# A change to a kernel

A Trainium2 kernel in raw Bass. Each change is traced through the code before it is run; then its result is given, and at the end why.

## The inputs

From the reference program:

~~~python
D_MODEL = 1024
BATCH = 1
SEQ = 1024
DEPTH = 1
DEC_BATCH = 8
DEC_SEQ = 4
PAST_LEN = 1024
PAGE_SIZE = 128
N_BRANCH = 4
BR_WIDTH = D_MODEL // 4
CHUNK = 128
A_GROUPS = 4
A_GDIM = BR_WIDTH // A_GROUPS
SC_WIDTH = 3
CF_WIDTH = 31
SB_HEADS = 4
SB_HDIM = BR_WIDTH // SB_HEADS
SB_BIAS_INIT = -6.0
Q_BLOCK = 128
D_FF = 2816
FFN_CONV = 3
PLE_DIM = 256
EPS = 1e-6
A_COLS = 2 * BR_WIDTH
B_COLS = 3 * BR_WIDTH
C_COLS = 2 * BR_WIDTH
D_COLS = 3 * BR_WIDTH
G_COLS = N_BRANCH * D_MODEL
IN_COLS = A_COLS + B_COLS + C_COLS + D_COLS + G_COLS
SPLITS = (A_COLS, A_COLS + B_COLS, A_COLS + B_COLS + C_COLS, A_COLS + B_COLS + C_COLS + D_COLS)
kernel_name = "hybrid_gated_branch_decoder_step"
~~~

The reference program's inputs, by name, type and shape:

~~~text
x_prompt: float32 [1, 1024, 1024]
x_sample: float32 [8, 4, 1024]
p_prompt: float32 [1, 1, 1024, 256]
p_sample: float32 [1, 8, 4, 256]
cache_k: float32 [1, 80, 128, 4, 64]
cache_v: float32 [1, 80, 128, 4, 64]
page_table: int32 [8, 8]
state_conv_b: float32 [1, 8, 2, 256]
state_conv_c: float32 [1, 8, 30, 256]
state_ffn_conv: float32 [1, 8, 2, 5632]
g_mix: float32 [1, 1024]
w_in: float32 [1, 1024, 6656]
ln_v_g: float32 [1, 256]
ln_v_b: float32 [1, 256]
w_sp: float32 [1, 4, 128, 128]
b_sp: float32 [1, 4, 128]
conv_b_w: float32 [1, 3, 256]
conv_c_w: float32 [1, 31, 256]
ln_c_g: float32 [1, 256]
ln_c_b: float32 [1, 256]
sb_bias: float32 [1, 4]
w_br: float32 [1, 4, 256, 1024]
w_o: float32 [1, 1024, 1024]
g_ffn: float32 [1, 1024]
w_up: float32 [1, 1024, 5632]
ffn_conv_w: float32 [1, 3, 5632]
w_down: float32 [1, 2816, 1024]
g_ple: float32 [1, 1024]
w_ple_gate: float32 [1, 1024, 1024]
w_ple: float32 [1, 256, 1024]
g_final: float32 [1024]
~~~

## The kernel

This version passes the check below. Parts that the changes do not touch are left out, as marked.

~~~python
from contextlib import ExitStack
import numpy as np
import concourse.bass as bass
from concourse import mybir
F32 = mybir.dt.float32
F32R = mybir.dt.float32r
I32 = mybir.dt.int32
ALU = mybir.AluOpType
ACT = mybir.ActivationFunctionType
P = 128
D_MODEL = 1024
KT = D_MODEL // P
TP = 1024
NB, TS = 8, 4
NS = NB * TS
T = TP + NS
CH = T // 3
NCH = 3
PC = TP - 2 * CH
W = 256
HEADS, HD = 4, 64
# ... lines 22 to 26 left out
N_PAGES, PAGE = 8, 128
N_PHYS = 80
EPS = 1e-6
N_MIX = 20
N_GATE = 32
QC = 512
NEG = -1.0e30
CW = 31
# ... lines 35 to 44 left out
def hybrid_layer(nc, d):
    units = units_of_prompt()
    NU = len(units)
    STEPS = NU + 1 + N_PAGES
    ctx = ExitStack()
    with ctx:
        def sem(name):
            return ctx.enter_context(nc.semaphore(name))
        base = 16512
        def at(name, shape, dt, offset):
            size = int(np.prod(shape[1:])) * 4
            assert offset % 32 == 0 and base + offset + size <= 229344, (name, offset, size)
            return nc.alloc_sbuf_tensor_at(name, shape, dt, offset=base + offset)
        w_raw = at("w_raw", [P, 2, 1280], F32, 0)
        w_hi = at("w_hi", [P, 2, 1280], F32R, 10240)
        w_lo = at("w_lo", [P, 2, 1280], F32R, 20480)
        h_hi = at("h_hi", [P, KT, T], F32R, 30720)
        h_lo = at("h_lo", [P, KT, T], F32R, 64512)
        C0 = 98304
# ... lines 64 to 70 left out
        M0 = C0 + 9088
        X = at("X", [P, KT, T], F32, M0)
        Q0 = M0 + 33792
# ... lines 74 to 77 left out
        one_col = small[:, 110:111]
        conv_b_w = small[:, 41:47]
        conv_c_w = small[:, 47:47 + 2 * CW]
        q = at("q", [P, 2, T], F32, M0)
# ... lines 82 to 87 stand in the diff
        spl = at("softplus", [P, 3, QC], F32, Q0 + 21504)
# ... lines 89 to 101 stand in the diff
        qbd = at("qbd", [P, 2, NB, 2, TS], F32, A0 + 3584)
# ... lines 103 to 121 stand in the diff
        acc = at("conv_sum", [P, LC - CW + 1], F32, Q0 + 27680)
        cv = at("cv", [P, 2, T], F32, Q0 + 8608)
        csq = at("csq", [P, 2, CH], F32, Q0 + 27680)
        cstd = at("cstd", [P, CH], F32, Q0 + 27680 + 2816)
        slots = at("slots", [P, 2, 2, 2, T], F32R, Q0 + 32896)
# ... lines 127 to 144 left out
        ps = ctx.enter_context(nc.psum_tensor("ps", [P, 8, 512], F32))
        w_in = [sem("w_in0"), sem("w_in1")]
        w_high = sem("w_high")
        w_split = sem("w_split")
# ... lines 149 to 153 left out
        a_full = sem("a_full")
        a_read = sem("a_read")
# ... lines 156 to 160 left out
        n_std = sem("n_std")
        n_t = sem("n_t")
        n_hi = sem("n_hi")
# ... lines 164 to 170 stand in the diff
        later_full, t_ready = sem("later_full"), sem("t_ready")
        a_ready, pv_done = sem("a_ready"), sem("pv_done")
        o_read = sem("o_read")
        kp_in = [sem(f"kp_in{g}") for g in range(2)]
        vp_in = sem("vp_in")
        states_in = sem("states_in")
# ... lines 177 to 183 left out
        va_stat, va_std, va_done = sem("va_stat"), sem("va_std"), sem("va_done")
        mix_full, mix_read = sem("mix_full"), sem("mix_read")
        tables_masked = sem("tables_masked")
        pads_ready = sem("pads_ready")
# ... lines 188 to 198 left out
        phases = [("w_mix", 0, N_MIX, 1024), ("w_gate", 0, N_GATE, 1280), ("w_o", 0, KT, 1024)]
# ... lines 200 to 204 left out
        first_tile = []
        n_tiles = 0
        for _, _, n, _ in phases:
# ... lines 208 to 211 left out
        for name, _, n, _ in phases:
# ... lines 213 to 219 left out
        def tokens(c):
            return slice(c * CH, (c + 1) * CH)
# ... lines 222 to 224 left out
        def sample_states(buf, pad):
            a = pad + TP
            return buf[:, a:a + NB * (pad + TS)].rearrange("p (b t) -> p b t", b=NB)[:, :, :pad]
# ... lines 228 to 246 left out
        def offset(i):
            _, qc, kb = units[i]
            return max(0, kb * P - qc * QC)
        def width(i):
            return slice(offset(i), QC) if i < NU else slice(0, P)
# ... lines 252 to 255 left out
        def is_last(i):
            return units[i][2] == 0 if i < NU else i == STEPS - 1
        def on_diagonal(i):
            return units[i][2] * P >= units[i][1] * QC if i < NU else i == NU
# ... lines 260 to 270 stand in the diff
            return sum(1 for j in range(min(i, STEPS)) if is_last(j))
        def pages(engine, g, cache, ring, landed):
            page = N_PAGES - 1 - g
            for b in range(NB):
                phys = engine.value_load(ptab[0:1, b * N_PAGES + page:b * N_PAGES + page + 1],
                                         min_val=0, max_val=N_PHYS - 1)
                src = d[cache][bass.ds(phys, 1)].rearrange("a p n -> p (a n)")
                engine.dma_start(ring[:, b, :], src).then_inc(landed, 16)
        block = ctx.enter_context(nc.Block())
        @block.sync
        def _(sp):
            def weights(ph, p0=0, p1=None):
                name, t0, n, cols = phases[ph]
                b = first_tile[ph]
                p1 = n // 2 if p1 is None else p1
# ... lines 286 to 289 left out
                with sp.Fori(p0, p1) as p:
                    for j in range(2):
                        sp.wait_ge(w_split, p * 2 + (b + j - 1))
                        one(p, j)
            sp.dma_start(X[:, :, tokens(0)], d["x"][0]).then_inc(x_in[0], 16)
            for name, dst in (("small", small), ("mean1024", mean1024), ("mean256", mean256),
                              ("ident", ident), ("ffn_w", ffn_w), ("ffn_state", ffn_state)):
                sp.dma_start(dst[:], d[name]).then_inc(consts_in, 16)
            for j in range(2):
                sp.dma_start(X[:, :, tokens(1 + j)], d["x"][1 + j]).then_inc(x_in[1 + j], 16)
                sp.dma_start(w_raw[:, j, 0:1024], d["w_mix"][j]).then_inc(w_in[j], 16)
            for name, dst in (("tri", tri), ("comp", comp), ("causal", causal), ("own", own),
# ... lines 302 to 334 stand in the diff
            sp.wait_ge(g_used, 3 * 24)
            for p in range(13, 16):
                weights(1, p, p + 1)
                for m in range(3 * (p - 13), min(KT, 3 * (p - 12))):
                    sp.dma_start(x_again[:, m, :].rearrange("p (c n) -> p c n", c=NCH),
                                 d["x"][:, :, m, :].rearrange("c p n -> p c n")).then_inc(x2_in, 16)
            for ph in range(2, PLE):
                weights(ph)
                if ph == UP[-1]:
                    sp.wait_ge(d_read, 3 * d_tiles(DOWN[-1]))
                    for t in range(2):
                        sp.dma_start(p_in[t][:], d["p"][:, t, :]).then_inc(p_land, 16)
            weights(PLE)
            for c in range(NCH):
                for h in range(2):
                    sp.wait_ge(n_t, 24 * 3 + 8 * c + 4 * h + 4)
                    t = slice(4 * h, 4 * h + 4)
                    sp.dma_start(d["y"][t, :, tokens(c)].rearrange("t p n -> p t n"),
                                 X[:, t, tokens(c)]).then_inc(out_y, 16)
            sp.wait_ge(out_y, 16 * 6)
        @block.gpsimd
        def _(pool):
            def lows(n, c):
                nt = norm_bufs[n][3]
                for t in range(KT):
                    if t in DVE_LOWS:
                        continue
                    i = 8 * (NCH * n + c) + t
# ... lines 363 to 379 stand in the diff
                            s, first = done_with[ph - 1]
                            pool.wait_ge(s, 3 * (first + phases[ph - 1][2] - 1 + j))
                        one(0, j)
                        if norm is not None:
# ... lines 384 to 386 left out
                s, first = done_with[ph]
                with pool.Fori(p0, p1) as p:
                    for j in range(2):
                        pool.wait_ge(s, p * 6 + 3 * (first + j - 1))
# ... lines 391 to 401 stand in the diff
                               ).then_inc(tables_masked, 1)
# ... lines 403 to 409 stand in the diff
        def _(pe):
            def product(j, blocks, rhs_hi, rhs_lo, out, full):
                last = 3 * len(blocks) - 1
                m = 0
                for i, b in enumerate(blocks):
                    wh = w_hi[:, j, b * P:(b + 1) * P]
                    wl = w_lo[:, j, b * P:(b + 1) * P]
                    for w_, r_ in ((wh, rhs_hi(i)), (wh, rhs_lo(i)), (wl, rhs_hi(i))):
                        mm = pe.matmul(out, w_, r_, start=(m == 0), stop=(m == last))
                        m += 1
                mm.then_inc(full, 1)
            def norm_sum(n, c):
                m = NCH * n + c
                pe.wait_ge(n_add, adds(n, 8 * c + 7 if n == 0 else 21 + c))
                if m >= 2:
# ... lines 425 to 431 stand in the diff
                            norm_sum(0, c1)
                    if c == 0:
                        pe.wait_ge(w_split, p * 2 + (b + j + 1))
                    if norm is not None:
                        for t in (6, 7):
                            pe.wait_ge(*lows_done(KT * (NCH * norm + c) + t))
                    if norm != 0:
# ... lines 439 to 446 stand in the diff
                        pe.wait_ge(d_read, dn * 3 + (c - 2))
                    if first is not None:
                        first(c)
                    product(j, blocks, lambda i: rhs_hi(i, c), lambda i: rhs_lo(i, c),
                            ps[:, 3 + c, 0:CH], d_full)
# ... lines 452 to 455 left out
            def transpose(src, n, bank):
                blk = n % 9
                w_ = P if blk < 8 else NS
                if n >= 2:
                    pe.wait_ge(tr_read, n - 1)
                for t in range(2):
                    mm = pe.transpose(ps[0:w_, bank, t * P:(t + 1) * P],
                                      src[:, t, blk * P:blk * P + w_], ident[:])
                mm.then_inc(tr_full, 1)
# ... lines 465 to 473 left out
            def scores(i):
                if i >= NU:
                    pe.wait_ge(z_read, i)
                elif i >= 2:
                    pe.wait_ge(z_read, i - 1)
                bank = z_bank(i)
                if i < NU:
# ... lines 481 to 484 left out
                    mm = pe.matmul(ps[:, bank, width(i)], k[r, h // 2, kc], q[r, h // 2, qs],
                                   start=True, stop=True)
                elif i == NU:
                    pe.wait_ge(qk_ready, 2)
                    for hp in range(2):
# ... lines 490 to 506 stand in the diff
                pe.wait_ge(sp_ready, i + 1)
                n = keys(i)
                if i < NU:
                    out = ps[:, chain_bank(i), width(i)]
                    pe.matmul(out, tri_r[:], spl_hi[:, i % 3, width(i)], start=is_first(i),
                              stop=False, skip_group_check=True)
                    pe.matmul(out, tri_r[:], spl_lo[:, i % 3, width(i)], start=False,
                              stop=is_last(i), skip_group_check=True).then_inc(later_full, 1)
                    return
                pe.matmul(ps[:, chain_bank(i), width(i)], tri[0:n, :], bufs(i)[2][0:n, width(i)],
                          start=is_first(i), stop=is_last(i), skip_group_check=True
                          ).then_inc(later_full, 1)
            def rest(i):
                pe.wait_ge(t_ready, i + 1)
                if i < NU and not is_last(i):
                    for part in (spl_hi, spl_lo):
                        pe.matmul(ps[:, chain_bank(i), width(i)], comp_r[:],
                                  part[:, i % 3, width(i)], start=False, stop=False,
                                  skip_group_check=True)
                elif not is_last(i):
                    n = keys(i)
                    pe.matmul(ps[:, chain_bank(i), width(i)], comp[0:n, :],
                              bufs(i)[2][0:n, width(i)], start=False, stop=False,
                              skip_group_check=True)
            def values(i):
                pe.wait_ge(a_ready, i + 1)
                if is_first(i) and chains_before(i):
                    pe.wait_ge(o_read, chains_before(i))
                if i < NU:
                    h, qc, kb = units[i]
                    r = HD * (h % 2)
                    mm = pe.matmul(ps[r:r + HD, 7, width(i)], vT[:, kb, h * HD:(h + 1) * HD],
                                   av[:, i % 3, width(i)], start=is_first(i), stop=is_last(i),
                                   skip_group_check=True)
# ... lines 541 to 578 stand in the diff
                    pe.wait_ge(tables_masked, 2)
                if m >= 2:
                    pe.wait_ge(mix_read, m - 1)
                if m < 4:
                    t, half = m // 2, m % 2
                    for c4 in range(4):
                        for g in range(2):
                            f = (2 * t + g) * 64
                            mm = pe.matmul(ps[64 * g:64 * g + 64, 4 + 2 * half,
# ... lines 588 to 590 left out
                else:
                    for t in range(2):
                        for g in range(2):
                            f = (2 * t + g) * 64
                            mm = pe.matmul(ps[64 * g:64 * g + 64, 4, t * NS:(t + 1) * NS],
# ... lines 596 to 611 stand in the diff
            pe.wait_ge(z_read, STEPS)
            def norm_of_c(m):
                if m >= 2 * NCH:
                    return
                c = m // 2
                if m % 2 == 0:
                    pe.wait_ge(c_conv, 2)
                    for t in range(2):
                        mm = pe.matmul(ps[:, 6, 0:CH], mean256[:], cv[:, t, tokens(c)],
                                       start=(t == 0), stop=(t == 1))
                    mm.then_inc(c_mean, 1)
                else:
                    pe.wait_ge(c_sq, c + 1)
                    for t in range(2):
                        mm = pe.matmul(ps[:, 7, 0:CH], mean256[:], csq[:, t, :],
# ... lines 627 to 716 left out
        def _(act):
# ... lines 718 to 735 left out
            def squares_and_norm(n, ph):
# ... lines 737 to 745 left out
                highs(n, 0)
                squares_of_tile(n, p, 1, d_read, count, (2,))
# ... lines 748 to 771 stand in the diff
                for t in range(KT):
                    i = KT * c + t
                    square(0, i, i % 3, X[:, t, tokens(c)])
            act.preload_act_table_set("sqrt_and_others")
# ... lines 776 to 788 left out
            def softplus_part(i):
                w, n = width(i), keys(i)
                z, out = bufs(i)[0][0:n, w], bufs(i)[1][0:n, w]
                act.wait_ge(z_read, i + 1)
                if i >= 2:
                    act.wait_ge(sp_high if i < NU else sp_ready, i - 1)
                act.activation(out, z, ACT.Abs).then_inc(lch, 1)
                act.wait_ge(lch, 2 * i + 1)
                act.activation(out, out, ACT.Exp, scale=-1.0).then_inc(lch, 1)
                act.wait_ge(lch, 2 * i + 2)
                act.activation(out, out, ACT.Ln, bias=one_col[0:n]).then_inc(l_ready, 1)
            def weights_of(i):
                w, n = width(i), keys(i)
                act.wait_ge(t_ready, i + 1)
                if i >= 3:
                    act.wait_ge(pv_done, i - 2)
                act.activation(bufs(i)[3][0:n, w], bufs(i)[0][0:n, w], ACT.Exp
                               ).then_inc(a_ready, 1)
            act.preload_act_table_set("natural_log_exp_and_others")
            for i in range(-2, NU + 2):
                if i >= 2:
# ... lines 810 to 843 stand in the diff
                act.wait_ge(prod_done, t + 1)
                act.dma_start(d["b_last"][t], last_cols(pb[:, t, :], 2)).then_inc(out_state, 16)
            for t in range(2):
                act.wait_ge(prod_done, t + 3)
                act.dma_start(d["c_last"][t], last_cols(pcv[:, t, :], CW - 1)
# ... lines 849 to 934 left out
        def _(dve):
            chain = [0]
            def link(ins):
                ins.then_inc(dch, 1)
                chain[0] = chain[0] + 1
                dve.wait_ge(dch, chain[0])
# ... lines 941 to 1026 left out
            for hp in range(2):
                dve.wait_ge(a_read, 3 * (hp + 1))
                for h2 in range(2):
                    r = slice(64 * h2, 64 * h2 + 64)
                    ins = dve.tensor_copy(qbd[r, hp, :, h2, :], as_samples(q[r, hp, TP:T]))
            ins.then_inc(qk_ready, 1)
# ... lines 1033 to 1040 stand in the diff
            def biased(i):
                w, n = width(i), keys(i)
                dve.wait_ge(z_full, i + 1)
                if 5 <= i < NU:
                    dve.wait_ge(a_ready, i - 4)
                elif i >= NU:
                    dve.wait_ge(a_ready, i - 3)
# ... lines 1048 to 1055 left out
            def exponent(i):
                w, n = width(i), keys(i)
                dve.wait_ge(later_full, i + 1)
                z = bufs(i)[0][0:n, w]
                bank = 3 + units[i][0] % 2 if i < NU else 3
                dve.wait_ge(z_read, i + 1)
                ins = dve.tensor_tensor(z, z, ps[0:n, bank, w], ALU.subtract)
                if on_diagonal(i):
                    link(ins)
                    m = bufs(i)[0][0:n, offset(i) if i < NU else 0:][:, 0:P]
                    ins = dve.tensor_tensor(m, m, (causal if i < NU else own)[0:n, 1, :], ALU.add)
                ins.then_inc(t_ready, 1)
            def softplus(i):
# ... lines 1069 to 1075 stand in the diff
                    dve.wait_ge(pv_done, i - 4)
                z, ln_part, out, _ = bufs(i)
                ins = dve.scalar_tensor_tensor(out=out[0:n, w], in0=z[0:n, w], scalar=0.0,
                                               in1=ln_part[0:n, w], op0=ALU.max, op1=ALU.add)
                if on_diagonal(i):
                    link(ins)
                    m = out[0:n, offset(i) if i < NU else 0:][:, 0:P]
                    ins = dve.tensor_tensor(m, m, (causal if i < NU else own)[0:n, 0, :], ALU.mult)
                if i < NU:
                    link(ins)
                    dve.tensor_copy(spl_hi[:, i % 3, w], spl[:, i % 3, w]).then_inc(sp_high, 1)
                else:
                    ins.then_inc(sp_ready, 1)
            def output(i):
                dve.wait_ge(pv_done, i + 1)
                if i < NU:
                    h, qc, _ = units[i]
                    r = slice(HD * (h % 2), HD * (h % 2) + HD)
                    dve.tensor_copy(q[r, h // 2, qc * QC:(qc + 1) * QC], ps[r, 7, :]
                                    ).then_inc(o_read, 1)
                else:
                    for hp in range(2):
                        for h2 in range(2):
                            r = slice(64 * h2, 64 * h2 + 64)
                            src = ps[r, 7, hp * 64:(hp + 1) * 64].rearrange(
                                "p (b h t) -> p b h t", b=NB, h=2)[:, :, h2, :]
                            ins = dve.tensor_copy(as_samples(q[r, hp, TP:T]), src)
                    ins.then_inc(o_read, 1)
# ... lines 1104 to 1113 left out
            def into_slot(s, src):
                link(dve.tensor_copy(slot_hi[:, s], src))
                dve.tensor_tensor(slot_lo[:, s], src, slot_hi[:, s], ALU.subtract
                                  ).then_inc(slot_ready, 1)
            def times_side(n, buf, pad, t):
                dve.wait_ge(a_read, 3 * (n + 1))
                dve.tensor_tensor(buf[:, pad:pad + TP], buf[:, pad:pad + TP], side[:, t, 0:TP],
                                  ALU.mult)
                dve.tensor_tensor(sample_cols(buf, pad), sample_cols(buf, pad),
                                  as_samples(side[:, t, TP:T]), ALU.mult).then_inc(prod_done, 1)
# ... lines 1124 to 1131 left out
            def mixed(m):
                dve.wait_ge(mix_full, m + 1)
                if m < 4:
# ... lines 1135 to 1142 left out
                    link(dve.tensor_tensor(u[:, t, part], u[:, t, part], va[:, t, part], ALU.mult))
                else:
                    dve.tensor_tensor(va[:, :, TP:T],
                                      ps[:, 4, 0:2 * NS].rearrange("p (t n) -> p t n", t=2),
# ... lines 1147 to 1194 stand in the diff
                m = bass.ds(p * 2 + j, 1)
                for c in range(NCH):
                    dve.wait_ge(a_read, p * 6 + ((a + j) * 3 + c + 1))
                    dve.wait_ge(d_full, p * 6 + ((dn + j) * 3 + c + 1))
                    g = gate[:, c, :]
                    dve.tensor_tensor(g, g, ps[:, 3 + c, 0:CH], ALU.mult).then_inc(d_read, 1)
# ... lines 1201 to 1249 left out
            for br in range(4):
# ... lines 1251 to 1255 left out
                elif br == 2:
                    for m in range(KT):
                        merge(m // 2, m % 2, a, dn, False)
                        c = m // 2
                        if c < NCH and m % 2 == 0:
                            dve.wait_ge(c_mean, c + 1)
                            for t in range(2):
                                ins = dve.tensor_tensor(cv[:, t, tokens(c)], cv[:, t, tokens(c)],
# ... lines 1264 to 1266 left out
                        elif c < NCH:
                            dve.wait_ge(c_std, c + 1)
                            link(dve.reciprocal(cstd[:], cstd[:]))
                            for t in range(2):
                                ins = dve.tensor_tensor(cv[:, t, tokens(c)], cv[:, t, tokens(c)],
# ... lines 1272 to 1357 left out
    w_in, w_br, w_up, w_down = i["w_in"][0], i["w_br"][0], i["w_up"][0], i["w_down"][0]
    a0, b0, c0, d0, g0 = 0, 512, 1280, 1792, 2560
# ... lines 1360 to 1362 left out
    w_mix = np.concatenate([tiles(w_in, o, o + n * P) for o, n in mix])
# ... lines 1364 to 1392 left out
    later = (q_ > k_).astype(f)
    causal = np.stack([later, np.where(q_ > k_, 0, NEG).astype(f)], axis=1)
    col = np.arange(P)
# ... lines 1396 to 1403 left out
    lnv = np.stack([np.broadcast_to(i[n][0], (P, W)) for n in ("ln_v_g", "ln_v_b")], axis=1)
    w_sp, b_sp = i["w_sp"][0], i["b_sp"][0]
    bsp = np.broadcast_to(b_sp.reshape(2, 2, 1, P), (2, 2, 64, P)).reshape(2, P, P).transpose(1, 0, 2)
    bss = np.broadcast_to(bsp[:, :, None, :TS], (P, 2, NB, TS)).reshape(P, 2, NS)
    wss = np.zeros((NB, TS, 4, NB, TS), f)
# ... lines 1409 to 1417 left out
        cache_v=i["cache_v"][0].reshape(N_PHYS, P, W),
        state_b=i["state_conv_b"][0].reshape(NB, 2, 2, P).transpose(2, 3, 0, 1),
        state_c=i["state_conv_c"][0].reshape(NB, CW - 1, 2, P).transpose(2, 3, 0, 1),
        lnv=lnv, wsp=w_sp.transpose(2, 0, 1), bsp=bsp, bss=bss, wss=wss.reshape(NS, 4, NS),
        w_mix=flat(w_mix), w_gate=flat(np.concatenate(gates)), w_o=flat(tiles(i["w_o"][0], 0, D_MODEL)),
# ... lines 1423 to 1451 left out
~~~

## The check

Each version is built for the chip and then run in the instruction-level simulator with its race detector on. The run must end, and the outputs must be finite and agree with the reference within bounds. A version can fail by a data race, a semaphore race, a deadlock, NaN or inf, wrong values, a read of memory that it has not written, or a refusal by the build. The simulator fills memory that was never written with NaN and refuses most reads of bytes that still belong to an earlier tile.

## Change 1, to the kernel above

~~~diff
--- before.py
+++ after.py
@@ -82,6 +82,7 @@
         k = at("k", [P, 2, T], F32, M0 + 8448)
         v = at("v", [P, 2, T], F32, M0 + 16896)
         vT = at("vT", [P, 9, W], F32, Q0)
+        vT_new = at("vT_new", [P, W], F32, Q0 + 32768)
         zb = at("zb", [P, 4, QC], F32, Q0 + 9216)
         zb_more = at("zb_more", [P, QC], F32, M0 + 23040)
         le = at("le", [P, 2, QC], F32, Q0 + 17408)
@@ -89,13 +90,13 @@
         spl_hi = at("softplus_hi", [P, 3, QC], F32R, M0 + 16896)
         spl_lo = at("softplus_lo", [P, 3, QC], F32R, Q0 + 21504)
         av = at("attend", [P, 3, QC], F32, Q0 + 27648)
-        tri_r = at("tri_r", [P, P], F32R, Q0 + 62720)
-        comp_r = at("comp_r", [P, P], F32R, Q0 + 63232)
-        k_pages = at("k_pages", [P, 2, NB, 2 * PAGE], F32, Q0 + 33792)
-        v_pages = at("v_pages", [P, NB, W], F32, Q0 + 50176)
-        A0 = Q0 + 58368
+        k_pages = at("k_pages", [P, 2, NB, 2 * PAGE], F32, Q0 + 42240)
+        v_pages = at("v_pages", [P, NB, W], F32, Q0 + 62976)
+        A0 = Q0 + 58624
         tri = at("tri", [P, P], F32, A0)
         comp = at("comp", [P, P], F32, A0 + 512)
+        tri_r = at("tri_r", [P, P], F32R, C0 + 5920)
+        comp_r = at("comp_r", [P, P], F32R, C0 + 6432)
         causal = at("causal", [P, 2, P], F32, A0 + 1024)
         own = at("own", [P, 2, P], F32, A0 + 2048)
         bcol = at("bcol", [P, P], F32, A0 + 3072)
@@ -103,19 +104,19 @@
         ptab = at("ptab", [1, NB * N_PAGES], I32, A0 + 4096)
         le_s = at("le_s", [P, 2, P], F32, Q0 + 19232)
         zb_s = at("zb_s", [P, 4, P], F32, Q0 + 20256)
-        spl_s = at("softplus_s", [P, 2, P], F32, Q0 + 22304)
-        av_s = at("attend_s", [P, 3, P], F32, Q0 + 23328)
-        va = at("va", [P, 2, T], F32, M0 + 16896)
+        spl_s = at("softplus_s", [P, 3, P], F32, Q0 + 22304)
+        av_s = at("attend_s", [P, 3, P], F32, Q0 + 23840)
+        va = at("va", [P, 2, T], F32, Q0 + 33792)
         side = at("side", [P, 2, T], F32, M0 + 8448)
         u = at("u", [P, 2, T], F32, M0 + 25344)
-        vaT = at("vaT", [P, 8, W], F32, Q0 + 62720)
+        vaT = at("vaT", [P, 8, W], F32, M0 + 16896)
         vaT_new = at("vaT_new", [P, W], F32, Q0 + 31744)
-        lnv = at("lnv", [P, 2, W], F32, Q0 + 24864)
-        wsp = at("wsp", [P, 4, P], F32, Q0 + 26912)
-        bsp = at("bsp", [P, 2, P], F32, Q0 + 28960)
-        bss = at("bss", [P, 2, NS], F32, Q0 + 29984)
-        wss = at("wss", [NS, 4, NS], F32, Q0 + 30240)
-        stat = at("stat", [P, 9, 8], F32, Q0 + 30752)
+        lnv = at("lnv", [P, 2, W], F32, Q0 + 25376)
+        wsp = at("wsp", [P, 4, P], F32, Q0 + 27424)
+        bsp = at("bsp", [P, 2, P], F32, Q0 + 29472)
+        bss = at("bss", [P, 2, NS], F32, Q0 + 30496)
+        wss = at("wss", [NS, 4, NS], F32, Q0 + 30752)
+        stat = at("stat", [P, 9, 8], F32, Q0 + 31264)
         pb = at("pb", [P, 2, LB], F32, Q0)
         pcv = at("pc", [P, 2, LC], F32, Q0 + 8608)
         bg = at("bg", [P, 2, T], F32, Q0 + 19232)
@@ -164,7 +165,9 @@
         n_lo, n_lo_dve = sem("n_lo"), sem("n_lo_dve")
         tr_full, tr_read = sem("tr_full"), sem("tr_read")
         qk_ready = sem("qk_ready")
+        va_act = sem("va_act")
         sp_high = sem("sp_high")
+        new_kept = sem("new_kept")
         z_full, z_read = sem("z_full"), sem("z_read")
         lch = sem("lch")
         l_ready, sp_ready = sem("l_ready"), sem("sp_ready")
@@ -260,11 +263,16 @@
         SLOTS = N_PAGES + 3
         def va_block(blk):
             return vaT[:, blk, :] if blk < 8 else vaT_new[0:NS, :]
+        MM = 3 * KT
+        SHARE = 4 * NCH * MM // NU
+        def chunk_done_by(i):
+            v, left = divmod(SHARE * i, MM)
+            return (6 + (v - 1) // NCH, (v - 1) % NCH) if left == 0 and 1 <= v <= 4 * NCH else None
         def bufs(i):
             if i < NU:
                 return (zb_more if i % 5 == 4 else zb[:, i % 5]), le[:, i % 2], spl[:, i % 3], \
                     av[:, i % 3]
-            return zb_s[:, i % 4], le_s[:, i % 2], spl_s[:, i % 2], av_s[:, i % 3]
+            return zb_s[:, i % 4], le_s[:, i % 2], spl_s[:, i % 3], av_s[:, i % 3]
         def z_bank(i):
             return 5 + i % 2 if i < NU else 5
         def chains_before(i):
@@ -302,33 +310,31 @@
                               ("bcol", bcol), ("ptab", ptab)):
                 sp.dma_start(dst[:], d[name]).then_inc(att_in, 16)
             weights(0, 1, 4)
-            for n in range(8, 10):
-                sp.wait_ge(w_split, n - 1)
-                sp.dma_start(w_raw[:, n % 2, 0:1024], d["w_mix"][n]).then_inc(w_in[n % 2], 16)
             sp.wait_ge(att_in, 16 * 6)
             def keys_of(g):
                 pages(sp, g, "cache_kT", k_pages[:, g % 2], kp_in[g % 2])
             keys_of(0)
             keys_of(1)
             pages(sp, 0, "cache_v", v_pages, vp_in)
-            sp.wait_ge(o_read, chains_before(NU))
+            for n in range(8, 13):
+                sp.wait_ge(w_split, n - 1)
+                sp.dma_start(w_raw[:, n % 2, 0:1024], d["w_mix"][n]).then_inc(w_in[n % 2], 16)
+            sp.wait_ge(new_kept, 1)
             for name, dst in (("lnv", lnv), ("wsp", wsp), ("bsp", bsp), ("bss", bss), ("wss", wss)):
                 sp.dma_start(dst[:], d[name]).then_inc(mixc_in, 16)
+            for t in range(2):
+                sp.dma_start(sample_states(pb[:, t, :], 2), d["state_b"][t]).then_inc(states_in, 16)
+                sp.dma_start(sample_states(pcv[:, t, :], CW - 1), d["state_c"][t]
+                             ).then_inc(states_in, 16)
+            tile_at = {0: 13, 2: 14, 3: 15, 5: 16, 6: 17, 8: 18, 9: 19}
             for s in range(SLOTS):
-                n = s + 9
-                if n >= 10:
+                if s in tile_at:
+                    n = tile_at[s]
                     sp.wait_ge(w_split, n - 1)
                     sp.dma_start(w_raw[:, n % 2, 0:1024], d["w_mix"][n]).then_inc(w_in[n % 2], 16)
                 if 2 <= s + 1 < N_PAGES:
                     sp.wait_ge(z_full, NU + s + 1)
                     keys_of(s + 1)
-                if s == 2:
-                    sp.wait_ge(pv_done, NU + 1)
-                    for t in range(2):
-                        sp.dma_start(sample_states(pb[:, t, :], 2), d["state_b"][t]
-                                     ).then_inc(states_in, 16)
-                        sp.dma_start(sample_states(pcv[:, t, :], CW - 1), d["state_c"][t]
-                                     ).then_inc(states_in, 16)
             weights(1, 0, 13)
             sp.wait_ge(slot_ready, 4)
             sp.wait_ge(out_state, 16 * 4)
@@ -363,17 +369,18 @@
                     pool.wait_ge(n_hi, i + 1)
                     pool.tensor_tensor(h_lo[:, t, tokens(c)], nt[:, t % 4, :],
                                        h_hi[:, t, tokens(c)], ALU.subtract).then_inc(n_lo, 1)
+            def split_tile(ph, p, j):
+                cols, b = phases[ph][3], first_tile[ph]
+                pool.wait_ge(w_in[j], p * 16 + 16 * (b // 2 + 1))
+                raw, hi, lo = w_raw[:, j, 0:cols], w_hi[:, j, 0:cols], w_lo[:, j, 0:cols]
+                pool.tensor_tensor(hi, raw, one_col.to_broadcast([P, cols]), ALU.mult
+                                   ).then_inc(w_high, 1)
+                pool.wait_ge(w_high, p * 2 + (b + j + 1))
+                pool.tensor_tensor(lo, raw, hi, ALU.subtract).then_inc(w_split, 1)
             def split(ph, p0=0, p1=None, norm=None):
-                _, _, n, cols = phases[ph]
-                b = first_tile[ph]
-                p1 = n // 2 if p1 is None else p1
+                p1 = phases[ph][2] // 2 if p1 is None else p1
                 def one(p, j):
-                    pool.wait_ge(w_in[j], p * 16 + 16 * (b // 2 + 1))
-                    raw, hi, lo = w_raw[:, j, 0:cols], w_hi[:, j, 0:cols], w_lo[:, j, 0:cols]
-                    pool.tensor_tensor(hi, raw, one_col.to_broadcast([P, cols]), ALU.mult
-                                       ).then_inc(w_high, 1)
-                    pool.wait_ge(w_high, p * 2 + (b + j + 1))
-                    pool.tensor_tensor(lo, raw, hi, ALU.subtract).then_inc(w_split, 1)
+                    split_tile(ph, p, j)
                 if p0 == 0:
                     for j in range(2):
                         if ph > 0:
@@ -391,11 +398,17 @@
                         one(p, j)
             pool.wait_ge(consts_in, 16 * 6)
             split(0, 0, 4, norm=0)
-            for i in range(NU):
-                w = width(i)
-                pool.wait_ge(sp_high, i + 1)
-                pool.tensor_tensor(spl_lo[:, i % 3, w], spl[:, i % 3, w], spl_hi[:, i % 3, w],
-                                   ALU.subtract).then_inc(sp_ready, 1)
+            for i in range(-1, NU + 2):
+                j = i + 1
+                if j < NU:
+                    w = width(j)
+                    pool.wait_ge(sp_high, j + 1)
+                    pool.tensor_tensor(spl_lo[:, j % 3, w], spl[:, j % 3, w], spl_hi[:, j % 3, w],
+                                       ALU.subtract).then_inc(sp_ready, 1)
+                if chunk_done_by(i) is not None and chunk_done_by(i)[1] == NCH - 1:
+                    n = chunk_done_by(i)[0] + 2
+                    pool.wait_ge(a_full, 3 * (n - 1))
+                    split_tile(0, n // 2, n % 2)
             pool.wait_ge(mixc_in, 16 * 5)
             pool.affine_select(out=wsp[:], in_=wsp[:], compare_op=ALU.is_ge, fill=0.0, base=0,
                                pattern=[[0, 4], [1, P]], channel_multiplier=-1
@@ -403,7 +416,7 @@
             pool.affine_select(out=wss[:], in_=wss[:], compare_op=ALU.is_ge, fill=0.0, base=0,
                                pattern=[[0, 4], [1, NS]], channel_multiplier=-1
                                ).then_inc(tables_masked, 1)
-            split(0, 4)
+            split(0, 6)
             for ph in range(1, len(phases)):
                 split(ph, norm={UP[0]: 1, PLE: 2}.get(ph))
         @block.tensor
@@ -425,7 +438,7 @@
                     pe.wait_ge(n_std, m - 1)
                 pe.matmul(ps[:, 6 + m % 2, 0:CH], mean1024[:], norm_bufs[n][1][:, c, :],
                           start=True, stop=True).then_inc(n_sum, 1)
-            def a_tile(p, j, b, a, norm=None, after=None):
+            def a_tile(p, j, b, a, norm=None):
                 for c in range(NCH):
                     if norm == 0 and c < 2:
                         for c1 in ((0, 1), (2,))[c]:
@@ -439,8 +452,20 @@
                         pe.wait_ge(a_read, a * 3 + (c - 2))
                     product(j, range(8), lambda i: h_hi[:, i, tokens(c)],
                             lambda i: h_lo[:, i, tokens(c)], ps[:, c, 0:CH], a_full)
-                    if after is not None:
-                        after(c)
+            def mix_part(g0, g1):
+                for g in range(g0, g1):
+                    v, m = divmod(g, MM)
+                    n, c = 6 + v // NCH, v % NCH
+                    if m == 0:
+                        if c == 0:
+                            pe.wait_ge(w_split, n + 1)
+                        pe.wait_ge(a_read, 3 * n + c - 2)
+                    blk, kind = divmod(m, 3)
+                    w_ = (w_lo if kind == 2 else w_hi)[:, n % 2, blk * P:(blk + 1) * P]
+                    r_ = (h_lo if kind == 1 else h_hi)[:, blk, tokens(c)]
+                    mm = pe.matmul(ps[:, c, 0:CH], w_, r_, start=(m == 0), stop=(m == MM - 1))
+                    if m == MM - 1:
+                        mm.then_inc(a_full, 1)
             def d_tile(j, dn, blocks, rhs_hi, rhs_lo, norm=None, first=None):
                 for c in range(NCH):
                     if not (isinstance(dn, int) and dn == 0):
@@ -490,17 +515,19 @@
                         mm = pe.matmul(ps[0:NS, bank, hp * 64:(hp + 1) * 64], k[:, hp, TP:T],
                                        qbd[:, hp].rearrange("p b h t -> p (b h t)"),
                                        start=True, stop=True)
-                else:
-                    g = i - NU - 1
+                mm.then_inc(z_full, 1)
+            def page_scores(i, piece):
+                g = i - NU - 1
+                hp, b = divmod(piece, NB)
+                if piece == 0:
+                    pe.wait_ge(z_read, i)
                     pe.wait_ge(kp_in[g % 2], 16 * NB * (g // 2 + 1))
-                    for hp in range(2):
-                        for b in range(NB):
-                            col = hp * 64 + b * 8
-                            mm = pe.matmul(ps[:, bank, col:col + 8],
-                                           k_pages[:, g % 2, b, hp * PAGE:(hp + 1) * PAGE],
-                                           qbd[:, hp, b].rearrange("p h t -> p (h t)"),
-                                           start=True, stop=True)
-                mm.then_inc(z_full, 1)
+                col = hp * 64 + b * 8
+                mm = pe.matmul(ps[:, z_bank(i), col:col + 8],
+                               k_pages[:, g % 2, b, hp * PAGE:(hp + 1) * PAGE],
+                               qbd[:, hp, b].rearrange("p h t -> p (h t)"), start=True, stop=True)
+                if piece == 2 * NB - 1:
+                    mm.then_inc(z_full, 1)
             def chain_bank(i):
                 return 3 + units[i][0] % 2 if i < NU else 3
             def later(i):
@@ -541,38 +568,36 @@
                 elif i == NU:
                     for hp in range(2):
                         mm = pe.matmul(ps[:, 7, hp * 64:(hp + 1) * 64],
-                                       vT[0:NS, 8, hp * P:(hp + 1) * P],
+                                       vT_new[0:NS, hp * P:(hp + 1) * P],
                                        bufs(i)[3][0:NS, hp * 64:(hp + 1) * 64],
                                        start=(hp == 0), stop=False, skip_group_check=True)
-                else:
-                    g = i - NU - 1
+                mm.then_inc(pv_done, 1)
+            def page_values(i, piece):
+                g = i - NU - 1
+                hp, b = divmod(piece, NB)
+                if piece == 0:
+                    pe.wait_ge(a_ready, i + 1)
                     pe.wait_ge(vp_in, 16 * NB * (g + 1))
-                    for hp in range(2):
-                        for b in range(NB):
-                            col = hp * 64 + b * 8
-                            mm = pe.matmul(ps[:, 7, col:col + 8],
-                                           v_pages[:, b, hp * P:(hp + 1) * P],
-                                           bufs(i)[3][:, col:col + 8], start=False,
-                                           stop=is_last(i), skip_group_check=True)
-                mm.then_inc(pv_done, 1)
+                col = hp * 64 + b * 8
+                mm = pe.matmul(ps[:, 7, col:col + 8], v_pages[:, b, hp * P:(hp + 1) * P],
+                               bufs(i)[3][:, col:col + 8], start=False, stop=is_last(i),
+                               skip_group_check=True)
+                if piece == 2 * NB - 1:
+                    mm.then_inc(pv_done, 1)
             for i in range(-3, NU + 4):
+                third = SHARE // 3
                 if i + 3 < NU:
                     scores(i + 3)
                 if 0 <= i < NU:
+                    mix_part(SHARE * i, SHARE * i + third)
                     later(i)
+                    mix_part(SHARE * i + third, SHARE * i + 2 * third)
                 if i >= 4:
                     values(i - 4)
                 if 1 <= i <= NU:
                     rest(i - 1)
-            def turn(s):
-                if s <= N_PAGES:
-                    scores(NU + s)
-                if 2 <= s:
-                    rest(NU + s - 2)
-                if 1 <= s <= N_PAGES + 1:
-                    later(NU + s - 1)
-                if 2 <= s:
-                    values(NU + s - 2)
+                if 0 <= i < NU:
+                    mix_part(SHARE * i + 2 * third, SHARE * (i + 1))
             def spatial(m):
                 if m == 0:
                     pe.wait_ge(va_done, 9)
@@ -596,16 +621,28 @@
                                            vaT_new[0:NS, f:f + 64], wss[:, 2 * t + g, :],
                                            start=True, stop=True)
                 mm.then_inc(mix_full, 1)
-            for n in range(6, 18):
-                def between(c):
-                    x = 3 * (n - 6) + c
-                    if c == 0 and n - 6 < SLOTS:
-                        turn(n - 6)
-                    if 6 <= x < 15:
-                        transpose(va, x + 3, 4 + 2 * (x % 2))
-                    if 21 <= x < 26:
-                        spatial(x - 21)
-                a_tile(n // 2, n % 2, 0, n, after=between)
+            for x in range(8 * NCH):
+                s, second = divmod(x, 2)
+                step = NU + s - 2 if second else NU + s
+                pieces = 1 <= step - NU <= N_PAGES
+                if second and NU <= step < STEPS:
+                    rest(step)
+                if second and 1 <= s <= N_PAGES + 1:
+                    later(NU + s - 1)
+                if step == NU:
+                    if second:
+                        pe.wait_ge(new_kept, 1)
+                    (values if second else scores)(step)
+                if pieces:
+                    for m in range(2 * NB):
+                        (page_values if second else page_scores)(step, m)
+                mix_part((4 * NCH + x) * MM, (4 * NCH + x + 1) * MM)
+                if 1 <= x < 10:
+                    if x == 1:
+                        pe.wait_ge(va_act, 1)
+                    transpose(va, x + 8, 4 + 2 * (x % 2))
+                if 14 <= x < 19:
+                    spatial(x - 14)
             for n in range(18, 20):
                 a_tile(n // 2, n % 2, 0, n)
             pe.wait_ge(o_read, chains_before(STEPS))
@@ -748,24 +785,24 @@
                 for c in (1, 2):
                     root(n, c)
                     highs(n, c)
-            def evacuate(a, dst, func=ACT.Copy, after_first=lambda: None):
+            def evacuate_chunk(a, c, dst, func=ACT.Copy):
+                act.wait_ge(a_full, a * 3 + (c + 1))
+                act.activation(dst[:, tokens(c)], ps[:, c, 0:CH], func).then_inc(a_read, 1)
+            def evacuate(a, dst, func=ACT.Copy, after=lambda c: None):
                 for c in range(NCH):
-                    act.wait_ge(a_full, a * 3 + (c + 1))
-                    act.activation(dst[:, tokens(c)], ps[:, c, 0:CH], func).then_inc(a_read, 1)
-                    if c == 0:
-                        after_first()
-            def evacuate_padded(a, dst, pad, after_first=lambda: None):
+                    evacuate_chunk(a, c, dst, func)
+                    after(c)
+            def evacuate_padded(a, dst, pad, after=lambda c: None):
                 for c in range(NCH):
                     act.wait_ge(a_full, a * 3 + (c + 1))
                     if c < NCH - 1:
                         act.activation(dst[:, pad + c * CH:pad + (c + 1) * CH], ps[:, c, 0:CH],
                                        ACT.Copy).then_inc(a_read, 1)
-                        if c == 0:
-                            after_first()
                     else:
                         act.activation(dst[:, pad + c * CH:pad + TP], ps[:, c, 0:PC], ACT.Copy)
                         act.activation(sample_cols(dst, pad), as_samples(ps[:, c, PC:CH]),
                                        ACT.Copy).then_inc(a_read, 1)
+                    after(c)
             act.wait_ge(consts_in, 16 * 6)
             def squares_of_chunk(c):
                 act.wait_ge(x_in[c], 16)
@@ -810,34 +847,39 @@
                     weights_of(i - 2)
                 if i + 2 < NU:
                     softplus_part(i + 2)
-            def turn(s):
-                if s < SLOTS:
+                if chunk_done_by(i) is not None:
+                    n, c = chunk_done_by(i)
+                    evacuate_chunk(n, c, (va if n < 8 else u)[:, n % 2, :])
+            act.wait_ge(a_read, 3 * 10)
+            act.activation(va[:], va[:], ACT.Gelu_apprx_tanh).then_inc(va_act, 1)
+            act.activation(u[:], u[:], ACT.Gelu_apprx_tanh).then_inc(va_act, 1)
+            def turn(n, c):
+                s, second = divmod(3 * (n - 10) + c, 2)
+                if not second and s <= N_PAGES:
                     act.preload_act_table_set("natural_log_exp_and_others")
-                    if s <= N_PAGES:
-                        softplus_part(NU + s)
-                    if 1 <= s <= N_PAGES + 1:
-                        weights_of(NU + s - 1)
-                    if 1 <= s - 2 < N_PAGES:
-                        act.wait_ge(pv_done, NU + s - 1)
-                        pages(act, s - 2, "cache_v", v_pages, vp_in)
+                    softplus_part(NU + s)
+                if second and 1 <= s <= N_PAGES + 1:
+                    act.preload_act_table_set("natural_log_exp_and_others")
+                    weights_of(NU + s - 1)
+                if second and 1 <= s - 2 < N_PAGES:
+                    act.wait_ge(pv_done, NU + s - 1)
+                    pages(act, s - 2, "cache_v", v_pages, vp_in)
             act.wait_ge(out_kv, 16 * 2)
-            for n in range(6, 8):
-                evacuate(n, va[:, n % 2, :], ACT.Gelu_apprx_tanh, lambda: turn(n - 6))
-            for n in range(8, 10):
-                evacuate(n, u[:, n % 2, :], ACT.Gelu_apprx_tanh, lambda: turn(n - 6))
             act.wait_ge(pads_ready, 4)
             for t in range(2):
-                evacuate_padded(10 + 2 * t, pb[:, t, :], 2, lambda: turn(4 + 2 * t))
-                evacuate(11 + 2 * t, side[:, t, :], ACT.Copy, lambda: turn(5 + 2 * t))
-                if t == 0:
+                n = 10 + 2 * t
+                evacuate_padded(n, pb[:, t, :], 2, lambda c: turn(n, c))
+                evacuate(n + 1, side[:, t, :], ACT.Copy, lambda c: turn(n + 1, c))
+                if t == 1:
                     act.wait_ge(va_stat, 9)
                     act.activation(stat[:, 0:8, 4:5], stat[:, 0:8, 7:8], ACT.Sqrt, bias=eps_col)
                     act.activation(stat[0:NS, 8:9, 4:5], stat[0:NS, 8:9, 7:8], ACT.Sqrt,
                                    bias=eps_col[0:NS]).then_inc(va_std, 1)
             for t in range(2):
-                evacuate_padded(14 + 2 * t, pcv[:, t, :], CW - 1, lambda: turn(8 + 2 * t))
+                n = 14 + 2 * t
+                evacuate_padded(n, pcv[:, t, :], CW - 1, lambda c: turn(n, c))
                 act.wait_ge(prod_done, t + 1)
-                evacuate(15 + 2 * t, side[:, t, :], ACT.Sigmoid, lambda: turn(9 + 2 * t))
+                evacuate(n + 1, side[:, t, :], ACT.Sigmoid, lambda c: turn(n + 1, c))
             act.wait_ge(va_done, 9)
             act.dma_start(d["va_out"], vaT_new[0:NS, :]).then_inc(out_va, 16)
             for t in range(2):
@@ -1033,8 +1075,8 @@
             dve.tensor_copy(tri_r[:], tri[:])
             dve.tensor_copy(comp_r[:], comp[:]).then_inc(qk_ready, 1)
             for n in range(9):
+                dve.wait_ge(tr_full, n + 1)
                 w_ = P if n < 8 else NS
-                dve.wait_ge(tr_full, n + 1)
                 dve.tensor_copy(vT[0:w_, n, :], ps[0:w_, 6 + n % 2, 0:W]).then_inc(tr_read, 1)
             dve.wait_ge(tr_read, 9)
             dve.wait_ge(out_kv, 16 * 2)
@@ -1069,7 +1111,7 @@
                 w, n = width(i), keys(i)
                 dve.wait_ge(l_ready, i + 1)
                 if i >= NU:
-                    dve.wait_ge(later_full, i)
+                    dve.wait_ge(z_full, i + 1)
                 elif i + 2 < NU:
                     dve.wait_ge(z_full, i + 3)
                 else:
@@ -1147,48 +1189,47 @@
                                       bss[:], ALU.add).then_inc(mix_read, 1)
                     dve.wait_ge(mix_read, m + 1)
                     link(dve.tensor_tensor(u[:, :, TP:T], u[:, :, TP:T], va[:, :, TP:T], ALU.mult))
-            for s in range(SLOTS + 1):
-                if s <= N_PAGES:
+            dve.tensor_copy(vT_new[0:NS, :], vT[0:NS, 8, :]).then_inc(new_kept, 1)
+            dve.wait_ge(new_kept, 1)
+            for t in range(2):
+                dve.memset(pb[:, t, 0:2], 0.0).then_inc(pads_ready, 1)
+                dve.memset(pcv[:, t, 0:CW - 1], 0.0).then_inc(pads_ready, 1)
+            for x in range(3 * 8):
+                s, second = divmod(x, 2)
+                if not second and s <= N_PAGES:
                     biased(NU + s)
-                if 1 <= s <= N_PAGES + 1:
-                    exponent(NU + s - 1)
-                if s <= N_PAGES:
                     softplus(NU + s)
-                if s == N_PAGES + 2:
-                    output(STEPS - 1)
-                    dve.wait_ge(o_read, chains_before(STEPS))
-                    into_slot(0, q[:])
-                    into_slot(1, u[:])
-                if 2 <= s < 5:
-                    for n in range(9 + 3 * (s - 2), 9 + 3 * (s - 1)):
-                        blk = n - 9
-                        rows = P if blk < 8 else NS
-                        dve.wait_ge(tr_full, n + 1)
-                        link(dve.tensor_copy(va_block(blk), ps[0:rows, 4 + 2 * ((n - 3) % 2), 0:W]))
-                        dve.bn_stats(stat[0:rows, blk, 0:6], va_block(blk)).then_inc(tr_read, 1)
-                        dve.wait_ge(tr_read, n + 1)
-                        dve.bn_aggr(stat[0:rows, blk, 6:8], stat[0:rows, blk, 0:6]
-                                    ).then_inc(va_stat, 1)
-                if s == 3:
-                    dve.wait_ge(pv_done, NU + 1)
-                    for t in range(2):
-                        dve.memset(pb[:, t, 0:2], 0.0).then_inc(pads_ready, 1)
-                        dve.memset(pcv[:, t, 0:CW - 1], 0.0).then_inc(pads_ready, 1)
-                if s == 6:
+                if second:
+                    if 1 <= s <= N_PAGES + 1:
+                        exponent(NU + s - 1)
+                    if s == N_PAGES + 2:
+                        output(STEPS - 1)
+                        dve.wait_ge(o_read, chains_before(STEPS))
+                        into_slot(0, q[:])
+                        into_slot(1, u[:])
+                if 1 <= x < 10:
+                    blk = x - 1
+                    rows = P if blk < 8 else NS
+                    dve.wait_ge(tr_full, x + 9)
+                    link(dve.tensor_copy(va_block(blk), ps[0:rows, 4 + 2 * (x % 2), 0:W]))
+                    dve.bn_stats(stat[0:rows, blk, 0:6], va_block(blk)).then_inc(tr_read, 1)
+                    dve.wait_ge(tr_read, x + 9)
+                    dve.bn_aggr(stat[0:rows, blk, 6:8], stat[0:rows, blk, 0:6]
+                                ).then_inc(va_stat, 1)
+                if x == 8:
+                    dve.wait_ge(states_in, 16 * 4)
+                    times_side(11, pb[:, 0, :], 2, 0)
+                if x == 13:
                     dve.wait_ge(mixc_in, 16 * 5)
                     dve.wait_ge(va_std, 1)
                     for blk in range(9):
                         normed_block(blk)
-                    dve.wait_ge(states_in, 16 * 4)
-                    times_side(11, pb[:, 0, :], 2, 0)
-                if s == 7:
-                    for m in range(3):
-                        mixed(m)
-                if s == 8:
-                    mixed(3)
-                    mixed(4)
                     times_side(13, pb[:, 1, :], 2, 1)
-                if s == 10:
+                if 14 <= x < 19:
+                    if x == 14:
+                        dve.wait_ge(va_act, 2)
+                    mixed(x - 14)
+                if x == 19:
                     times_side(15, pcv[:, 0, :], CW - 1, 0)
             times_side(17, pcv[:, 1, :], CW - 1, 1)
             def merge(p, j, a, dn, first, gate=gate):
~~~

### Trace

1. The diff in order.
- Addresses: `vT_new` is new. `tri_r`, `comp_r`, `k_pages`, `v_pages`, `A0`, `va`, `vaT` and the small tables move. `spl_s` gets three slots.
- Semaphores `va_act` and `new_kept` are new, as are `MM`, `SHARE` and `chunk_done_by`.
- SP: page loads come before tiles 8 to 12. The tables and states wait on `new_kept`. `tile_at` places tiles 13 to 19.
- Pool: tiles 8 to 11 are split inside the attention loop, then `split(0, 6)`.
- PE: `mix_part`, `page_scores`, `page_values` and a 24-trip loop.
- ACT: chunk evacuation in the loop, Gelu in place afterwards, `turn(n, c)`.
- DVE: `softplus` waits on `z_full`; the `vT_new` copy, pads and 24 trips are reordered.

2. Constants. T=1056, CH=352, and NU=48 is four heads of 4+8 units. STEPS=57, MM=24, SHARE=288/48=6, third=2. The loop issues exactly 288 matmuls, tiles 6 to 9. `chunk_done_by(4)`=(6,0) and `chunk_done_by(48)`=(9,2); both ACT and Pool loops reach 48.

3. Space. Q0=141184, so the limit relative to Q0 is 212832-141184=71648. `v_pages` ends at 62976+8192=71168. `k_pages` is 42240+16384=58624, which is A0. `ptab` ends at A0+4352=62976. `va` is 33792..42240. Small tables run 19232, 20256, 22304, 23840, 25376, 27424, 29472, 30496, 30752, 31264, and `stat` ends at 31552, below `vaT_new` at 31744. `vT_new` is 32768..33792. No overlap among live ones, and it fits.

4. Do `tri_r` and `comp_r` at C0+5920..6944 hit a constant? The lines that lay out C0 are left out. The two end below M0=C0+9088, and nothing printed shows a clash.

5. `mix_part` banks and waits. Chunk v uses bank c in 0..2, and scores use 5 and 6, chains 3 and 4, values 7. A `start=True` clears only its own bank, as the Trainium skill's PSUM page says, so interleaved groups survive. `a_read` needs 3(n-1)+c+1=3n+c-2, as written. For n=6, c=0 this is 16, from the first evacuation of tile 5. For x=0, v=12 gives n=10; x=23 gives v=35, n=17.

6. Weight ring. Pool at i=12, 24, 36, 48 splits n=8, 9, 10, 11 after `a_full` 3(n-1)=21, 24, 27, 30, that is, tile n-2 finished. PE wants `w_split` 9 only at i=24. SP loads n=10 after `w_split` 9, and n=12 after 11 (Pool i=36), none of which depends on `new_kept`. `split(0, 6)` starts at tile 12 with `a_full` 33. SP at s=2 waits for `w_split` 13, which needs PE x=2; s=5 waits for 15, which needs x=8; s=6 waits for 16, x=11. Key page g=2 is issued at s=1 for x=6, g=5 at s=4 for x=12, g=7 at s=6 for x=16. No cycle.

7. Can moving page loads ahead of tile 8 overwrite norm scratch? `weights(0, 1, 4)` has already waited for `w_split` 6, so tile 5 was split after `a_full` 12 and all of tile 0's h rows were consumed. The scratch is dead.

8. Tail schedule. PE odd x=2s+1 does `rest(46+s)`, `later(47+s)`, values(46+s). Its `a_ready` comes from ACT turn 2s-1, its `t_ready` from DVE x=2s-1, its `sp_ready` from DVE x=2s-2. DVE `softplus(48+s)` needs ACT turn 2s, which follows `a_full` of the same x, and that product follows only the scores. At x=21 step 56 runs the last values, and DVE `output(56)` is at x=21. No circular wait.

9. Is `z_full, i + 1` enough for `spl_s`? The slot was read by `rest(i-3)`. Scores i=48+s are at x=2s, and `rest(45+s)` is at x=2s-1, earlier on in-order PE. Three slots close it. With the old two slots this would not hold; `spl_s` has three. `zb_s`: `a_ready` i-3 frees the slot of i-4. `av_s`: `pv_done` i-2 frees i-3.

10. `sp_ready` has two incrementers. DVE's step 48 waits for `z_full` 49, and PE reached that after `later(47)` had waited for `sp_ready` 48, so Pool's increments precede it.

11. `vT_new` overlaps `av[:, 2]`, last read by `values(47)`. `output(47)` waits for `pv_done` 48; the prompt loop that calls it is left out, but the copy is placed after it. The pcv pads at Q0+8608 and state columns at Q0+8400 overwrite `vT[:, 8]`; DVE waits `new_kept` before the memsets, and SP waits it before the DMAs. PE waits it before step 48 at x=5.

12. `va` and `u`. ACT waits `a_read` 30 before the in-place Gelu. PE waits `va_act` 1 at x=1, DVE `va_act` 2 at x=14. `vaT` covers `spl_hi` and `zb_more`; the first write follows `tr_full` 10, after `values(47)`. `side` over `k` is written after x=3, past `scores(48)`.

13. Transposes: n=x+8 runs 9..17, DVE waits x+9, and banks 4+2*(x%2) match on both sides. Bank 4 held head 3's chain, consumed before `a_ready` 48. `va_stat` 9 is reached at DVE x=9, ACT waits after turn 11, DVE x=13 takes `va_std`, and PE needs `va_done` 9 at x=14.

14. `into_slot` at x=21 covers `va`, `tri`, `ptab` and `v_pages`. `pv_done` 57 is behind every reader: page indices were loaded before the `vp_in` and `kp_in` that PE waited for, and `mixed` ended at x=18.

15. V pages: ACT loads g=s-2 after `pv_done` 48+s-1, the count that page g-1 gives. Side reuse: tile 15 waits `prod_done` 1 (DVE x=8), tile 17 waits 2 (x=13). The lambdas run at once, so `n` is right.

16. Forecast. No fault was found on the printed lines. The riskiest new access is the early overwrite of `vT[:, 8]` by pads and states while step 48 is pending; `new_kept` and `vT_new` close it. The remaining doubt is the hidden layout at C0+5920.

Verdict before the run: it passes the check (chance of passing: 83 in 100).

### Result

The version passed the check.

## Why change 1 passed

A near version read memory that it had not written, or went out of bounds:

~~~text
RuntimeError: Attempt to read data for sbuf tensor tri_76 (id: 33) accessed memory that's potentially conflicting with
  - tri_r_78 (line 57, 
~~~

From that version to this one:

~~~diff
--- before.py
+++ after.py
@@ -96,6 +96,6 @@
         tri = at("tri", [P, P], F32, A0)
         comp = at("comp", [P, P], F32, A0 + 512)
-        tri_r = at("tri_r", [P, P], F32R, A0)
-        comp_r = at("comp_r", [P, P], F32R, A0 + 512)
+        tri_r = at("tri_r", [P, P], F32R, C0 + 5920)
+        comp_r = at("comp_r", [P, P], F32R, C0 + 6432)
         causal = at("causal", [P, 2, P], F32, A0 + 1024)
         own = at("own", [P, 2, P], F32, A0 + 2048)
~~~

The easiest place to break was the new home of `tri_r` and `comp_r`. `v_pages`, moved to `Q0 + 62976` with its size unchanged, now covers part of their old place (`Q0 + 62720` to `Q0 + 63744`), so they had to move. The plain `tri` and `comp` stay live after the copies `dve.tensor_copy(tri_r[:], tri[:])` and `dve.tensor_copy(comp_r[:], comp[:])`: for steps 48 to 56 `later` reads `tri[0:n, :]`, and `rest` reads `comp[0:n, :]` for steps 48 to 55.

The near version put `tri_r` at `A0` and `comp_r` at `A0 + 512`, exactly on `tri` and `comp`. The copy made those bytes belong to `tri_r`. The message names a read of `tri` conflicting with `tri_r`; the instruction is likely the matmul in `later(48)`, since the message names no instruction. The rule, from the message, is that bytes last written under one name may not be read under another in the simulator, which refuses most such reads.

Here `C0 + 5920` and `C0 + 6432` give 512 bytes each, ending at `C0 + 6944`, below `M0`. The neighbours inside the constants region are left out; the passing run shows no conflict there. The kernel before the change was protected by the separate place at `Q0 + 62720`. Whether the near version would give wrong values on a chip is not run.

The trace in hindsight. Step 4 came closest: it asked whether the new addresses hit a neighbour. It did not ask why `tri_r` must stay apart from `tri`, which `later` still reads in steps 48 to 56; that is the near version's fault. Steps 9 and 11 close the other real risks, the third `spl_s` slot and the early `vT_new` copy. Step 4 rests on the left-out layout at `C0`, step 11 on the left-out `LB` and prompt loop, both with the doubt stated or implied. The run settles the `C0` doubt for the simulator.

To carry over. When a change moves a rounded copy of a constant table, list every later read of the unrounded name: if any follows the copy, the two need separate bytes, even when the copy looks like an in-place conversion.
